# A change to a kernel

A Trainium2 kernel in Tile for eight cores. Each change is traced through the code before it is run; then its result is given, and at the end why.

## The inputs

From the reference program:

~~~python
D_MODEL = 1024
BATCH = 1
SEQ = 1024
DEPTH = 1
D_PLE = 256
RET_HEAD_DIM = 128
RET_WIDTH = D_MODEL // 2
RET_HEADS = RET_WIDTH // RET_HEAD_DIM
RET_CHUNK = 128
RWKV_HEAD_DIM = 64
RWKV_WIDTH = D_MODEL - RET_WIDTH
RWKV_HEADS = RWKV_WIDTH // RWKV_HEAD_DIM
DECAY_LORA = 64
AAA_LORA = 64
GATE_LORA = 128
D_FF = ((8 * D_MODEL + 3 * 256 - 1) // (3 * 256)) * 256
RET_COLS = 4 * RET_WIDTH
RWKV_COLS = 3 * RWKV_WIDTH + DECAY_LORA + AAA_LORA + GATE_LORA
IN_COLS = RET_COLS + RWKV_COLS
NORM_EPS = 1e-6
RET_GN_EPS = 1e-5
RWKV_GN_EPS = 64e-5
kernel_name = "hybrid_retention_rwkv7_parallel_heads"
_first_inputs = setup_float32
_narrow_inputs = setup_float32
~~~

The reference program's inputs, by name, type and shape, before any split over the cores:

~~~text
x: bfloat16 [1, 1024, 1024]
p: bfloat16 [1, 1, 1024, 256]
norm_mix_w: bfloat16 [1, 1024]
w_in: bfloat16 [1, 1024, 3840]
ret_norm_w: bfloat16 [1, 512]
rw_mu: bfloat16 [1, 1792]
rw_w0: bfloat16 [1, 512]
rw_w2: bfloat16 [1, 64, 512]
rw_a0: bfloat16 [1, 512]
rw_a2: bfloat16 [1, 64, 512]
rw_g2: bfloat16 [1, 128, 512]
rw_k_k: bfloat16 [1, 512]
rw_k_a: bfloat16 [1, 512]
rw_r_k: bfloat16 [1, 8, 64]
rw_ln_w: bfloat16 [1, 512]
rw_ln_b: bfloat16 [1, 512]
w_o: bfloat16 [1, 1024, 1024]
norm_ffn_w: bfloat16 [1, 1024]
w_gate: bfloat16 [1, 1024, 2816]
w_up: bfloat16 [1, 1024, 2816]
w_down: bfloat16 [1, 2816, 1024]
norm_ple_w: bfloat16 [1, 1024]
w_ple_gate: bfloat16 [1, 1024, 1024]
w_ple_up: bfloat16 [1, 256, 1024]
final_norm_w: bfloat16 [1024]
~~~

## The kernel

This version passes the check below. Parts that the changes do not touch are left out, as marked.

~~~python
from contextlib import ExitStack
import numpy as np
import ml_dtypes
import concourse.bass as bass
from concourse import mybir
from concourse.libnrt import PhysicalAddress
from concourse.replica_groups import get_dma_mask_from_physical, logical_to_physical_core_id
BF = mybir.dt.bfloat16
F32 = mybir.dt.float32
ALU = mybir.AluOpType
ACT = mybir.ActivationFunctionType
ALL8 = ("core_a", "core_b", "hbm")
GROUPS = [list(range(8))]
LC = 0.5 * float(np.exp(-0.5))
def input_shard_spec():
    return {
        "x": (None, ALL8, None),
        "p": (None, None, ALL8, None),
        "rw_w0": (None, ALL8),
        "rw_a0": (None, ALL8),
        "rw_k_k": (None, ALL8),
        "rw_k_a": (None, ALL8),
# ... lines 23 to 60 left out
def kernel(tc, ins, outs):
    nc = tc.nc
    out = outs[0]
    V, S, G, PE, SP = nc.vector, nc.scalar, nc.gpsimd, nc.tensor, nc.sync
# ... lines 65 to 70 left out
    def mm(o, l, r, start=True, stop=True, skip=False):
        return PE.matmul(o, lhsT=l, rhs=r, start=start, stop=stop, skip_group_check=skip)
    chain = []
    def wdma(o, i, window=2):
        ins_ = SP.dma_start(out=o, in_=i)
        if len(chain) >= window:
            tc.add_manual_dep(
                ins_.ins,
                chain[-window].ins.name,
                mybir.DependencyInfo(mybir.DependencyClass.Sync, mybir.DependencyReason.DATA),
                reason="prefetch window",
            )
        chain.append(ins_)
        return ins_
    wpool = tc.sbuf_pool(name="weights", bufs=1, side="right")
    pool = tc.sbuf_pool(name="keep", bufs=1)
    with wpool as wp, pool as kp, ExitStack() as wu_stack, tc.psum_pool(name="ps1", bufs=1) as pp:
        wg = wp.tile([128, 8, 2816], BF, name="wg")
        wo = wp.tile([128, 8, 1024], BF, name="wo")
        pack = kp.tile([128, 898], BF, name="pack")
        xo = kp.tile([128, 1024], BF, name="xo")
        nmr = kp.tile([8, 128], BF, name="nmr")
        vr = kp.tile([19, 128], BF, name="vr")
        va = kp.tile([6, 128], BF, name="va")
        vecf = kp.tile([128, 40], F32, name="vecf")
        mixT = [kp.tile([128, 4, 128], BF, name=f"mixT{h}") for h in range(2)]
        up = kp.tile([128, 1024], BF, name="up")
        gsb = kp.tile([128, 512], BF, name="gsb")
        ones = kp.tile([128, 128], BF, name="ones")
        mhalf = kp.tile([128, 8], F32, name="mhalf")
        eps = kp.tile([128, 4], F32, name="eps")
        fnw = kp.tile([128, 1024], BF, name="fnw")
# ... lines 103 to 115 left out
        with tc.sbuf_pool(name="p1", bufs=1) as p1, ExitStack() as pm_stack:
            pm = pm_stack.enter_context(tc.sbuf_pool(name="pm", bufs=1, side="right"))
            w5 = pm.tile([128, 8, 128], BF, name="w5")
            w4 = pm.tile([128, 8, 128], BF, name="w4")
            w3 = pm.tile([128, 8, 128], BF, name="w3")
            wq = pm.tile([128, 8, 128], BF, name="wq")
            wk = pm.tile([128, 8, 128], BF, name="wk")
            w5g = p1.tile([128, 8, 128], BF, name="w5g")
            wgate = p1.tile([128, 8, 512], BF, name="wgate")
            trig = pm.tile([128, 1024], BF, name="trig")
            rmask = p1.tile([128, 128], BF, name="rmask")
            rcol = p1.tile([128, 3], F32, name="rcol")
            wa2 = p1.tile([128, 64], BF, name="wa2")
            g2 = p1.tile([128, 512], BF, name="g2")
            po = p1.tile([128, 256], BF, name="po")
            wpu = p1.tile([128, 2, 1024], BF, name="wpu")
            lnw = p1.tile([128, 64], BF, name="lnw")
            lnb = p1.tile([128, 64], BF, name="lnb")
            rnw = p1.tile([128, 512], BF, name="rnw")
# ... lines 135 to 143 left out
            sq0 = pm.tile([128, 1024], BF, name="sq0", tag="e2", bufs=4)
            st = p1.tile([128, 8], F32, name="st")
            S.activation(sq0[:], xo[:], ACT.Square, accum_out=st[:, 0:1])
            def late(o, i):
                S.dma_start(out=o, in_=i)
            def twice(n):
                return vr[n : n + 1, :].rearrange("o (h f) -> o h f", h=2)
            def dup(v):
                return v.unsqueeze(1).broadcast_to([1, 2, 64])
# ... lines 153 to 193 left out
            def wload(dst, src, kn=4, window=2, lo=0, hi=2816):
                for f0 in range(lo, hi, 512):
                    fn = min(512, 2816 - f0)
                    for k in range(0, 8, kn):
                        wdma(dst[:, k : k + kn, f0 : f0 + fn], src[:, k : k + kn, f0 : f0 + fn], window)
            wload(wg, wgr, 4, 3)
            if True:
                def bank(n, b, dt=F32, w=512):
                    return pp.tile([128, w], dt, name=n, tag=f"b{b}", bufs=1)
                class Two:
                    def __init__(self, n, b):
                        self.t = [bank(f"{n}_{h}", b + h) for h in range(2)]
                    def __getitem__(self, idx):
                        p, f = idx
                        h = f.start // 512
                        return self.t[h][p, f.start - 512 * h : f.stop - 512 * h]
                ALLP = slice(0, 128)
                xnA = pm.tile([128, 9, 8, 128], BF, name="xnA")
                V.memset(xnA[:, 0, :, 127:128], 0.0)
                lrA = pm.tile([128, 9, 128], BF, name="lrA")
# ... lines 214 to 216 left out
                xn = pm.tile([128, 1024], BF, name="xn", tag="e2", bufs=4)
# ... lines 218 to 224 left out
                xnO = p1.tile([128, 8, 128], BF, name="xnO")
                lrO = p1.tile([128, 128], BF, name="lrO")
                plr = bank("plr", 2, F32, 128)
                for z in range(2):
                    K = slice(4 * z, 4 * z + 4)
# ... lines 230 to 245 left out
                gw = p1.tile([128, 512], BF, name="gw")
                gth = p1.tile([128, 512], BF, name="gth", tag="s_kn", bufs=1)
# ... lines 248 to 250 left out
                gsum = p1.tile([128, 512], BF, name="gsum")
                S.copy(gsum[:], psg[:])
                pva = bank("pva", 3, BF, 40)
                PE.transpose(pva[:, 0:6], va[:], ident[0:6, 0:6])
                om = p1.tile([128, 10], F32, name="om")
# ... lines 256 to 262 left out
                rkw = p1.tile([128, 2], BF, name="rkw")
                dg = [p1.tile([128, 128], BF, name=f"dg{i}") for i in range(2)]
                def columns():
                    V.tensor_copy(vecf[:, 3:4], pvr[:, 0:1])
                    V.tensor_copy(vecf[:, 7:9], pvr[:, 1:3])
                    V.tensor_scalar(om[:, 3:4], vecf[:, 3:4], -1.0, 1.0, op0=ALU.mult, op1=ALU.add)
                    V.tensor_scalar(om[:, 7:8], vecf[:, 7:8], 0.5, None, op0=ALU.mult)
                    V.tensor_scalar(om[:, 8:9], vecf[:, 7:8], -0.5, 1.0, op0=ALU.mult, op1=ALU.add)
                    V.tensor_scalar(rkw[:], half, vecf[:, 8:9], None, op0=ALU.mult)
                    V.memset(om[0:64, 3:4], 1.0)
                    V.memset(vecf[0:64, 3:4], 0.0)
                prevc = p1.tile([128, 8], BF, name="prevc")
                queue = []
                def fil(n):
                    for _ in range(min(n, len(queue))):
                        queue.pop(0)()
                def proj_one(dst, w, h, k):
                    mm(
                        dst[:].rearrange("p (r t) -> p r t", r=4),
                        w[:, k, 0:128],
                        xnA[:, 1 + 4 * h : 5 + 4 * h, k, :],
                        start=(k == 0),
                        stop=(k == 7),
                    )
                def proj(dst, w, h, ks=range(8)):
                    for k in ks:
                        proj_one(dst, w, h, k)
                def wt(n):
                    return p1.tile([128, 512], BF, name=n, tag="s_" + n, bufs=1)
                def c64(n, tag, bufs=2):
                    return p1.tile([128, 8, 64], BF, name=n, tag=tag, bufs=bufs)
                def flat(t):
                    return t[:].rearrange("p c t -> p (c t)")
                def f32(n):
                    return p1.tile([128, 512], F32, name=n, tag="f", bufs=5)
                def s1(n):
                    return p1.tile([128, 512], BF, name=n, tag="s_" + n, bufs=1)
                t5 = pm.tile([128, 1024], BF, name="t5", tag="e2", bufs=4)
                h5 = pm.tile([128, 1024], BF, name="h5", tag="e2", bufs=4)
                vraw = pm.tile([128, 1026], BF, name="vraw")
# ... lines 303 to 306 left out
                r_ = p1.tile([128, 512], BF, name="r_")
                k_ = p1.tile([128, 512], BF, name="k_")
                vtok = p1.tile([128, 8, 128], BF, name="vtok")
                Wa = p1.tile([128, 8, 128], BF, name="Wa")
                dgg = [p1.tile([128, 128], BF, name=f"dgg{i}") for i in range(2)]
                gdb = p1.tile([128, 128], BF, name="gdb")
                n2 = p1.tile([128, 2, 4], F32, name="n2")
                M2 = p1.tile([128, 8, 64], BF, name="M2")
                onesf = p1.tile([128, 1], F32, name="onesf")
# ... lines 316 to 320 left out
                def q_proj(nm, w, b, k):
# ... lines 322 to 330 left out
                    if k == 7:
                        raw[nm] = pm.tile([128, 512], BF, name="raw" + nm)
                        S.copy(raw[nm][:], psqk[nm][:])
                def products(nm, E):
                    rc = pm.tile([128, 512], BF, name="rc" + nm)
                    rs2 = pm.tile([128, 512], BF, name="rs" + nm)
                    E.tensor_tensor(rc[:], raw[nm][:], trig[:, 0:512], op=ALU.mult)
                    E.tensor_tensor(rs2[:], raw[nm][:], trig[:, 512:1024], op=ALU.mult)
                    rot[nm] = (rc, rs2)
                mine = p1.tile([128, 2, 512], BF, name="mine")
                rr = p1.tile([128, 2, 2, 512], BF, name="rr")
                def rope(n, nm, sc, b):
                    rc, rs2 = rot[nm]
                    pr = bank("pr" + nm, b)
                    mm(pr[:], ident, rc[:], stop=False)
                    mm(pr[:], rotm, rs2[:], start=False)
                    if n:
                        S.activation(mine[:, n, :], pr[:], ACT.Copy, scale=sc)
                    else:
                        V.tensor_scalar(mine[:, n, :], pr[:], sc, None, op0=ALU.mult)
                def chunk(n, c):
                    return rr[:, c // 4, n, (c % 4) * 128 : (c % 4) * 128 + 128]
# ... lines 353 to 370 left out
                def v_tok(g):
                    pv = bank(f"pv{g}", 6 + g)
                    for c in range(4 * g, 4 * g + 4):
                        O = slice((c % 4) * 128, (c % 4) * 128 + 128)
                        mm(pv[:, O], vraw[:, 2 + c * 128 : 130 + c * 128], dg[0][:], stop=False)
                        mm(pv[:, O], vraw[:, 1 + c * 128 : 129 + c * 128], dg[1][:], start=False)
                    S.copy(vtok[:, 4 * g : 4 * g + 4, :].rearrange("p c t -> p (c t)"), pv[:])
                def gd_gate():
                    psd = bank("psd", 0, F32, 132)
                    for k in range(8):
                        mm(psd[:, 1:129], w5g[:, k, :], xnO[:, k, :], start=(k == 0), stop=(k == 7))
                    for k in range(8):
                        mm(psd[:, 0:1], w5g[:, k, :], prevc[:, k : k + 1], start=(k == 0), stop=(k == 7))
                    gdc = p1.tile([128, 130], BF, name="gdc")
                    S.copy(gdc[:, 0:129], psd[:, 0:129])
                    return gdc
                def gd_finish(gdc):
                    psd2 = bank("psd2", 7, F32, 128)
                    mm(psd2[:], dgg[0][:], gdc[:, 1:129], stop=False)
                    mm(psd2[:], dgg[1][:], gdc[:, 0:128], start=False)
                    S.activation(gdb[:], psd2[:], ACT.Tanh, scale=0.5)
                mats = {}
                held = {}
                def masked_mm(nm, lh, rh, g, b):
                    if nm not in mats:
                        mats[nm] = p1.tile([128, 8, 128], BF, name=nm + "T", tag="m_" + nm, bufs=1)
                    psm = held[nm, g] = bank(f"psm{nm}{g}", b)
                    for c in range(4 * g, 4 * g + 4):
                        H, t0 = where(c)
                        T = slice(t0, t0 + 128)
                        mm(psm[:, (c % 4) * 128 : (c % 4) * 128 + 128], lh[H, T], rh[H, T])
                def masked_op(nm, mask, g, split=False):
                    dst, psm = mats[nm], held[nm, g]
                    G4 = slice(4 * g, 4 * g + 4)
                    mb = mask.unsqueeze(1).broadcast_to([128, 4, 128])
                    if split:
                        S.copy(dst[:, G4].rearrange("p c t -> p (c t)"), psm[:])
                        G.tensor_tensor(dst[:, G4], dst[:, G4], mb, op=ALU.mult)
                    else:
                        V.tensor_tensor(dst[:, G4], psm[:].rearrange("p (c t) -> p c t", c=4), mb, op=ALU.mult)
                def masked(nm, lh, rh, mask, g, b):
                    masked_mm(nm, lh, rh, g, b)
                    masked_op(nm, mask, g)
                def low_block(X21):
                    p21 = bank("p21", 0, BF)
                    for c in range(8):
                        PE.transpose(p21[0:64, c * 64 : c * 64 + 64], X21[P2, c, :], ident[P2, P2])
                    S.copy(XT12[0:64].rearrange("p c t -> p (c t)"), p21[0:64, :])
                def w_keys():
                    pta = bank("pta", 5, BF)
                    for j in range(4):
                        PE.transpose(pta[:, j * 128 : (j + 1) * 128], at[:, j * 128 : (j + 1) * 128], ident)
                    V.tensor_tensor(
                        Wa[:, :, 0:64].rearrange("p (g j) f -> p g j f", g=2),
                        pta[:].rearrange("p (j g f) -> p g j f", j=4, g=2),
                        n2[:].unsqueeze(3).broadcast_to([128, 2, 4, 64]),
                        op=ALU.mult,
                    )
                def w_values():
                    psq = bank("psq0", 5)
                    for c in range(8):
                        mm(psq[:, c * 64 : (c + 1) * 64], mats["ak"][:, c, :], vtok[:, c, 64:128])
                    for g in range(2):
                        G4 = slice(4 * g, 4 * g + 4)
                        V.tensor_tensor(Wa[:, G4, 64:128], psq[:, 256 * g : 256 * g + 256].rearrange("p (c f) -> p c f", c=4), n2b[:, G4], op=ALU.mult)
                def tokens(nm, src, b):
                    ptt = bank("pt" + nm, b, BF)
                    for j in range(4):
                        PE.transpose(ptt[:, j * 128 : (j + 1) * 128], src[:, j * 128 : (j + 1) * 128], ident)
                    mats[nm] = ptt
                def tokens_keep(nm):
                    tk = p1.tile([128, 4, 128], BF, name=nm)
                    S.copy(tk[:].rearrange("p j f -> p (j f)"), mats[nm][:])
                    mats[nm] = tk
                def where(c):
                    g, j = divmod(c, 4)
                    return slice(64 * g, 64 * g + 64), j * 128
                def block_mm(dst, lh, rh, start=True):
                    for c in range(8):
                        for b in range(2):
                            B = slice(64 * b, 64 * b + 64)
                            mm(dst[B, c * 64 : c * 64 + 64], lh[B, c, :], rh[B, c, :], start=start, skip=not start)
# ... lines 453 to 455 left out
                def shift5(h):
                    C = slice(h * 512, (h + 1) * 512)
                    if h == 0:
                        V.tensor_scalar(t5[:, C], lrf[:, 128 + 512 * h : 640 + 512 * h], om[:, 1:2], None, op0=ALU.mult)
                    V.tensor_scalar(h5[:, C], lrf[:, 127 + 512 * h : 639 + 512 * h], vecf[:, 1:2], None, op0=ALU.mult)
                    V.tensor_tensor(h5[:, C], h5[:, C], t5[:, C], op=ALU.add)
                    S.activation(h5[0:64, C], h5[0:64, C], ACT.Tanh)
                def scale4(s, h):
                    P, H = slice(64 * s, 64 * s + 64), slice(64 * h, 64 * h + 64)
                    S.activation(t4[s][H, :], ps4[h][P, :], ACT.Copy, scale=om[P, 0:1])
                def shift4(s, h):
                    P, H = slice(64 * s, 64 * s + 64), slice(64 * h, 64 * h + 64)
                    hh = (r_, k_)[s]
                    if h == 0:
                        V.tensor_copy(hh[H, 0:1], t4[s][H, 0:1])
                    else:
                        V.scalar_tensor_tensor(hh[H, 0:1], ps4[0][P, 511:512], vecf[P, 0:1], t4[s][H, 0:1], op0=ALU.mult, op1=ALU.add)
                    V.scalar_tensor_tensor(hh[H, 1:512], ps4[h][P, 0:511], vecf[P, 0:1], t4[s][H, 1:512], op0=ALU.mult, op1=ALU.add)
                def lora(h):
                    H = slice(64 * h, 64 * h + 64)
                    mm(psz[H, :], wa2[0:64, :], h5[0:64, h * 512 : (h + 1) * 512])
                    mm(psa[H, :], wa2[64:128, :], h5[64:128, h * 512 : (h + 1) * 512])
# ... lines 478 to 496 left out
                cmid = p1.tile([128, 5], F32, name="cmid")
                V.tensor_tensor_scan(gcum[:], thz[:], onesf[:].broadcast_to([128, 512]), 0.0, op0=ALU.add, op1=ALU.add)
                V.tensor_copy(cmid[:, 0:4].unsqueeze(2), gv[:, :, 63:64])
                V.tensor_tensor(gc[:].rearrange("p (j t) -> p j t", j=4), gv, cmid[:, 0:4].unsqueeze(2).broadcast_to([128, 4, 128]), op=ALU.subtract)
                scale4(1, 0)
                shift4(1, 0)
# ... lines 503 to 535 left out
                V.tensor_tensor(M2[:], gtc.unsqueeze(1).broadcast_to([128, 8, 64]), n2b, op=ALU.mult)
                P2 = slice(64, 128)
                X = c64("x0", "X")
                psx = [bank(f"psx{g}", 4 + g) for g in range(2)]
                for g in range(2):
                    for c in range(4 * g, 4 * g + 4):
                        H, t0 = where(c)
                        for b in range(2):
                            T = slice(t0 + 64 * b, t0 + 64 * b + 64)
                            mm(psx[g][64 * b : 64 * b + 64, (c % 4) * 64 : (c % 4) * 64 + 64], at[H, T], bt[H, T])
                for g in range(2):
                    G4 = slice(4 * g, 4 * g + 4)
                    V.tensor_tensor(X[:, G4], psx[g][:, 0:256].rearrange("p (c t) -> p c t", c=4), M2[:, G4], op=ALU.mult)
                for h in range(2):
                    S.copy(vraw[:, 2 + h * 512 : 514 + h * 512], ps3[h][:])
                fil(6)
                pxt = bank("pxt", 5, BF)
                for c in range(8):
                    for b in range(2):
                        B = slice(64 * b, 64 * b + 64)
                        PE.transpose(pxt[B, c * 64 : c * 64 + 64], X[B, c, :], ident[B, B])
                XT = c64("xt0", "XT")
                S.copy(flat(XT), pxt[:])
                shift4(0, 0)
                shift4(0, 1)
                TT = c64("tt0", "TT")
# ... lines 562 to 567 left out
                for lev in range(1, 6):
# ... lines 569 to 571 left out
                    if lev < 5:
                        block_mm(psXT, X, XT)
                        XTn = c64(f"xt{lev}", "XT")
                        S.copy(flat(XTn), psXT[:])
                        XT = XTn
                    if lev == 1:
                        mm(psT[:], ident, flat(TT), skip=True)
                    else:
                        block_mm(psT, X, TT, start=False)
                        TT = c64(f"tt{lev - 1}", "TT")
                        S.copy(flat(TT), psT[:])
                    X = Xn
                    if lev == 1:
# ... lines 585 to 599 left out
                    elif lev == 4:
                        v_tok(1)
                        for g in range(2):
                            G4 = slice(4 * g, 4 * g + 4)
                            V.tensor_tensor(X21[P2, G4], ps21[g][P2, :].rearrange("p (c t) -> p c t", c=4), n2b[P2, G4], op=ALU.mult)
                    else:
# ... lines 606 to 610 left out
                TT = c64("tt5", "TT")
                S.copy(flat(TT), psT[:])
                pn2 = bank("pn2", 7, F32, 16)
                for j in range(4):
# ... lines 615 to 617 left out
                bv = p1.tile([128, 8, 64], BF, name="bv", tag="s_ta", bufs=1)
                sb = p1.tile([128, 2, 4], F32, name="sb")
# ... lines 620 to 623 left out
                yra = p1.tile([128, 8, 64], BF, name="yra")
                yr = p1.tile([128, 8, 64], BF, name="yr", tag="s_Gi", bufs=1)
                rktok = p1.tile([128, 8, 128], BF, name="rktok")
                Rf = p1.tile([128, 8, 64], F32, name="Rf", tag="f", bufs=5)
                Rb = p1.tile([128, 8, 64], BF, name="Rb", tag="s_Gp", bufs=1)
                sm = p1.tile([128, 8, 128], BF, name="sm")
                def ret_tokens(b):
                    pk = bank("pk", b, BF, 1024)
                    for c in range(8):
                        PE.transpose(pk[:, c * 128 : (c + 1) * 128], chunk(0, c), ident)
                    mats["pk"] = pk
                def ret_update():
                    psU = bank("psU", 4)
                    for c in range(7):
                        mm(psU[:, c * 64 : (c + 1) * 64], rktok[:, c, :], vtok[:, c, 0:64])
                    return psU
                def ret_state(c):
                    if c == 0:
                        V.tensor_copy(Rf[:, 1, :], psU[:, 0:64])
                    else:
                        V.scalar_tensor_tensor(Rf[:, c + 1, :], Rf[:, c, :], rcol[:, 2:3], psU[:, c * 64 : (c + 1) * 64], op0=ALU.mult, op1=ALU.add)
                def ret_scores(g):
                    pss[g] = bank(f"pss{g}", g)
                    for j in range(4):
                        mm(pss[g][:, j * 128 : (j + 1) * 128], chunk(0, 4 * g + j), chunk(1, 4 * g + j))
                def ret_mask(g):
                    G4 = slice(4 * g, 4 * g + 4)
                    mb = rmask[:].unsqueeze(1).broadcast_to([128, 4, 128])
                    V.tensor_tensor(sm[:, G4], sm[:, G4], mb, op=ALU.mult)
                pss = {}
                def ret_out():
                    psR = bank("psR", 0)
                    for c in range(8):
                        O = slice(c * 64, (c + 1) * 64)
                        mm(psR[:, O], sm[:, c, :], vtok[:, c, 0:64], stop=(c == 0))
                        if c > 0:
                            mm(psR[:, O], chunk(1, c), Rb[:, c, :], start=False)
                    S.activation(flat(yr), psR[:], ACT.Copy, scale=rcol[:, 1:2])
                pT = p1.tile([128, 256], BF, name="pT")
                def rwkv_gate():
                    psg2 = bank("psg2", 1)
                    mm(psg2[:], gdb[:], g2[:], stop=False)
                    mm(psg2[:], ones[:], g2[:], start=False)
                    mats["g"] = psg2
                def ple_in():
                    ptp = bank("ptp", 7, BF, 256)
                    for k in range(2):
                        PE.transpose(ptp[:, k * 128 : (k + 1) * 128], po[:, k * 128 : (k + 1) * 128], ident)
                    S.copy(pT[:], ptp[:])
                def ple_up(h):
                    psu = bank(f"psu{h}", (7, 2)[h])
                    for k in range(2):
                        mm(psu[:], pT[:, k * 128 : (k + 1) * 128], wpu[:, k, h * 512 : (h + 1) * 512], start=(k == 0), stop=(k == 1))
                    mats["u", h] = psu
                def ple_keep(h):
                    S.activation(up[:, h * 512 : h * 512 + 512], mats["u", h][:], ACT.Copy, scale=0.5)
                W = Wa
                R2 = p1.tile([128, 8, 128], BF, name="R2", tag="m_ak", bufs=1)
                L1, L2 = slice(0, 64), slice(64, 128)
                pw = Two("pw", 2)
                def split_copy(dst, src, P):
                    V.tensor_copy(dst[P, 0:4, :].rearrange("p c f -> p (c f)"), src[P, 0:512])
                    S.copy(dst[P, 4:8, :].rearrange("p c f -> p (c f)"), src[P, 512:1024])
                for c in range(8):
                    mm(pw[L1, c * 128 : (c + 1) * 128], TT[L1, c, :], W[L1, c, :])
                split_copy(W, pw, L1)
                ph = p1.tile([64, 12], F32, name="ph")
                V.tensor_tensor(ph[0:64, 0:3], cmid[0:64, 1:4], cmid[0:64, 0:3], op=ALU.subtract)
                V.tensor_tensor(ph[0:64, 8:9], gcum[0:64, 511:512], cmid[0:64, 3:4], op=ALU.subtract)
                V.tensor_copy(ph[0:64, 9:10], cmid[64:128, 0:1])
                V.tensor_tensor(ph[0:64, 3:4], ph[0:64, 8:9], ph[0:64, 9:10], op=ALU.add)
                V.tensor_tensor(ph[0:64, 4:7], cmid[64:128, 1:4], cmid[64:128, 0:3], op=ALU.subtract)
                S.activation(ph[0:64, 0:7], ph[0:64, 0:7], ACT.Exp, scale=-LC)
                tokens("bk", bt, 0)
                fil(1)
                pw2 = Two("pw2", 4)
                for c in range(8):
                    mm(pw2[L2, c * 128 : (c + 1) * 128], XT12[:, c, :], W[:, c, :])
                split_copy(R2, pw2, L2)
                tokens_keep("bk")
                tokens("kk", kt, 7)
                fil(1)
                for c in range(8):
                    mm(pw[L2, c * 128 : (c + 1) * 128], TT[L2, c, :], R2[L2, c, :])
                split_copy(W, pw, L2)
                tokens_keep("kk")
                masked_mm("rb", bt, rt, 0, 6)
                masked_op("rb", le, 0)
                btok, ktok = mats["bk"], mats["kk"]
                fil(1)
                HT = p1.tile([64, 8, 128], BF, name="HT")
                MT = p1.tile([64, 8, 64], BF, name="MT", tag="s_Gf", bufs=1)
                mv = p1.tile([128, 8, 2], F32, name="mv")
                ysb = p1.tile([128, 8, 64], BF, name="ysb", tag="s_am", bufs=1)
                rs = p1.tile([128, 8], F32, name="rs")
                nb = p1.tile([128, 8], F32, name="nb")
                psM = bank("psM", 5)
                for c in range(8):
                    g, j = divmod(c, 4)
                    mm(psM[0:64, c * 64 : (c + 1) * 64], W[:, c, 0:64], btok[:, j, 64 * g : 64 * g + 64], stop=False)
                    mm(psM[0:64, c * 64 : (c + 1) * 64], sel0, sel0, start=False)
                V.tensor_copy(MT[:].rearrange("p c f -> p (c f)"), psM[0:64, :])
                psS = bank("psS", 2)
                psY = {}
                def ys(c):
                    return psY[c // 4][:, (c % 4) * 64 : (c % 4) * 64 + 64]
                for c in range(8):
                    g, j = divmod(c, 4)
                    O = slice(c * 64, (c + 1) * 64)
                    mm(psS[0:64, O], btok[:, j, 64 * g : 64 * g + 64], W[:, c, 64:128], start=(c == 0), skip=True)
                    mm(psS[0:64, O], ktok[:, j, 64 * g : 64 * g + 64], vtok[:, c, 64:128], start=False, skip=True)
                rbT = mats["rb"]
                psH = {}
                def h_out(g):
                    psH[g] = bank(f"psH{g}", (6, 1)[g])
                    mm(psH[g][0:64, :], sel1 if g else sel0, rt[:], skip=True)
                    for c in range(4 * g, 4 * g + 4):
                        mm(psH[g][0:64, (c % 4) * 128 : (c % 4) * 128 + 128], W[:, c, 0:64], rbT[:, c, :], start=False, skip=True)
                    S.copy(HT[:, 4 * g : 4 * g + 4, :].rearrange("p j t -> p (j t)"), psH[g][0:64, :])
                def stats(cs, between=None):
                    bs = {}
                    for c in cs:
                        bs[c] = p1.tile([128, 6], F32, name=f"bs{c}", tag="bs", bufs=4)
                        V.bn_stats(bs[c][:], ys(c))
                        if between:
                            between(c)
                    for c in cs:
                        V.bn_aggr(mv[:, c, :], bs[c][:])
                def scales(g):
                    Q = slice(4 * g, 4 * g + 4)
                    V.tensor_scalar(nb[:, Q], mv[:, Q, 1], 64e-5, None, op0=ALU.add)
                    G.tensor_tensor(rs[:, Q], nb[:, Q], mhalf[:, 0:4], op=ALU.pow)
                ymid = p1.tile([128, 4, 64], F32, name="ymid")
                def normalise(cs):
                    Q = slice(cs[0], cs[-1] + 1)
                    V.scalar_tensor_tensor(nb[:, Q], mv[:, Q, 0], -1.0, rs[:, Q], op0=ALU.mult, op1=ALU.mult)
                    yield
                    for c in cs:
                        S.activation(ysb[:, c, :], ys(c), ACT.Identity, scale=rs[:, c : c + 1], bias=nb[:, c : c + 1])
                def affine(Q):
                    n = Q.stop - Q.start
                    V.tensor_tensor(ysb[:, Q], ysb[:, Q], lnw[:].unsqueeze(1).broadcast_to([128, n, 64]), op=ALU.mult)
                    V.tensor_tensor(ysb[:, Q], ysb[:, Q], bv[:, Q], op=ALU.add)
                px = []
                def pxs(f):
                    return px[f // 4][:, (f % 4) * 128 : (f % 4) * 128 + 128]
                def resid(fs):
                    for f in fs:
                        if f % 4 == 0:
                            px.append(bank(f"px{f // 4}", 6 + f // 4))
                        mm(pxs(f), xo[:, f * 128 : (f + 1) * 128], ident, start=(f % 4 == 0), skip=True)
                def centre(c):
                    V.scalar_tensor_tensor(ymid[:, c - 4, :], ys(c), mv[:, c, 0:1], lnw[:], op0=ALU.subtract, op1=ALU.mult)
                def rescale(c):
                    V.scalar_tensor_tensor(ysb[:, c, :], ymid[:, c - 4, :], rs[:, c : c + 1], bv[:, c, :], op0=ALU.mult, op1=ALU.add)
                states = {}
                def step(c):
                    O = slice(c * 64, (c + 1) * 64)
                    Sc = p1.tile([64, 64], BF, name=f"S{c}", tag="Sc", bufs=7)
                    V.tensor_scalar(Sc[:], psS[0:64, (c - 1) * 64 : c * 64], ph[0:64, c - 1 : c], None, op0=ALU.mult)
                    if c < 7:
                        mm(psS[0:64, O], MT[:, c, :], Sc[:], start=False, skip=True)
                    states[c] = Sc
                def y_own(c):
                    mm(ys(c), rbT[:, c, :], W[:, c, 64:128], start=(c % 4 == 0), skip=True)
                    mm(ys(c), mats["rk"][:, c, :], vtok[:, c, 64:128], start=False, skip=True)
                def y_state(c):
                    mm(ys(c), HT[:, c, :], states[c][:], start=False, skip=True)
                S.activation(st[:, 7:8], mhalf[:, 0:1], ACT.Silu)
                gdc = gd_gate()
                fil(8)
                step(1)
                ret_tokens(4)
                S.activation(flat(rktok), mats["pk"][:], ACT.Copy, scale=rcol[:, 0:1])
                step(2)
                products("q", V)
                ple_in()
                step(3)
                rope(1, "q", 1.0, 1)
                swap_halves(1)
                step(4)
                psU = ret_update()
                masked_mm("rb", bt, rt, 1, 5)
                step(5)
                ret_state(0)
                ret_state(1)
                masked_mm("rk", kt, rt, 1, 3)
                masked_op("rk", le, 1, True)
                step(6)
                ret_state(2)
                masked_op("rb", le, 1)
                ple_up(0)
                ple_keep(0)
                masked_mm("rk", kt, rt, 0, 0)
                step(7)
                ret_state(3)
                ret_state(4)
                masked_op("rk", le, 0)
                h_out(0)
                h_out(1)
                ret_state(5)
                ret_state(6)
                S.copy(Rb[:, 1:8, :], Rf[:, 1:8, :])
                pm_stack.close()
                wup = wu_stack.enter_context(tc.sbuf_pool(name="wupool", bufs=1, side="right", reuse_waits="tile"))
                wu = wup.tile([128, 8, 2816], BF, name="wu")
                for k, window in zip(range(0, 8, 2), (2, 2, 3, 4)):
                    wdma(wu[:, k : k + 2, 0:512], wur[:, k : k + 2, 0:512], window)
                wload(wu, wur, 2, 4, 512, 1536)
                wu_box.append(wu)
                psY[0], psY[1] = bank("psY0", 3), bank("psY1", 5)
                for c in range(4):
                    y_own(c)
                for c in range(1, 4):
                    y_state(c)
                for c in range(4, 8):
                    y_own(c)
                for c in range(4, 8):
                    y_state(c)
                stats(range(4))
                scales(0)
                ret_scores(0)
                ret_scores(1)
                for g in range(2):
                    S.copy(sm[:, 4 * g : 4 * g + 4].rearrange("p c t -> p (c t)"), pss[g][:])
                gd_finish(gdc)
                rwkv_gate()
                psgl = bank("psgl", 4)
                for k in range(6, 8):
                    mm(psgl[:], xnO[:, k, :], wgate[:, k, :], start=(k == 6), stop=False)
                stats(range(4, 8))
                scales(1)
                centre(5)
                centre(6)
                for _ in normalise(range(0, 4)):
                    centre(7)
                    ret_mask(0)
                    ret_mask(1)
                for _ in normalise(range(4, 5)):
                    pass
                resid(range(1))
                ret_out()
                S.activation(gsb[:], mats["g"][:], ACT.Copy, scale=0.5)
                pvn = bank("pvn", 0, BF, 40)
                PE.transpose(pvn[:, 0:19], vr[:], ident[0:19, 0:19])
                mm(psgl[:], ident, gsum[:], start=False)
                S.activation(gth[:], psgl[:], ACT.Silu)
                S.activation(st[:, 6:7], mhalf[:, 0:1], ACT.Sqrt, scale=-1.0)
                for c in (5, 6, 7):
                    rescale(c)
                affine(slice(0, 5))
                resid(range(1, 8))
                ple_up(1)
                yw = p1.tile([128, 8, 64], BF, name="yw", tag="s_m_", bufs=1)
                with tc.collective(replica_groups=GROUPS, shared_outs=[yra[:], yw[:]], sems=2) as cc:
                    inc1 = cc.remote_dma_broadcast_einops(yw[:], ysb[:], remote_sem=cc.sems[1], rearrange="R p S f -> S p R f")
                    inc0 = cc.remote_dma_broadcast_einops(yra[:], yr[:], remote_sem=cc.sems[0], rearrange="R p S f -> S p R f")
                    cc.wait_inc(cc.sems[1], inc1, acquire=[yw[:]])
                    cc.wait_inc(cc.sems[0], inc0, acquire=[yra[:]])
                yv = yra[:].rearrange("p (n e) f -> p n (e f)", n=4)
                mr = p1.tile([128, 512], BF, name="mr", tag="s_kt", bufs=1)
                mvr = p1.tile([128, 4, 2], F32, name="mvr")
                br = [p1.tile([128, 6], F32, name=f"br{n}", tag="br", bufs=4) for n in range(4)]
                mw = p1.tile([128, 512], BF, name="mw", tag="s_bt", bufs=1)
                V.tensor_tensor(mw[:], yw[:].rearrange("p r f -> p (r f)"), gsb[:], op=ALU.mult)
                G.tensor_tensor(gw[:], gth[:], rnw[:], op=ALU.mult)
                pmw = bank("pmw", 1, BF)
                for n in range(4):
                    PE.transpose(pmw[:, n * 128 : (n + 1) * 128], mw[:, n * 128 : (n + 1) * 128], ident)
                for n in range(4):
                    if n > 1:
                        cut = slice(2 * n - 4, 2 * n - 2)
                        V.tensor_copy(mixT[1][:, cut].rearrange("p n t -> p (n t)"), pmw[:, 256 * n - 512 : 256 * n - 256])
                    V.bn_stats(br[n][:], yv[:, n, :])
                for n in range(4):
                    V.bn_aggr(mvr[:, n, :], br[n][:])
                rsr = p1.tile([128, 4], F32, name="rsr")
                S.activation(rsr[:], mvr[:, :, 1], ACT.Sqrt, bias=eps[:, 2:3])
                S.copy(vecf[:, 24:40], pvn[:, 3:19])
                mc = p1.tile([128, 2, 128], F32, name="mc", tag="f", bufs=5)
                for n in range(2):
                    V.scalar_tensor_tensor(mc[:, n], yv[:, n, :], mvr[:, n, 0:1], gw[:, n * 128 : n * 128 + 128], op0=ALU.subtract, op1=ALU.mult)
                V.reciprocal(rsr[:], rsr[:])
                S.activation(mr[:, 0:128], mc[:, 0], ACT.Copy, scale=rsr[:, 0:1])
                for n in (2, 3):
                    V.tensor_scalar(mr[:, n * 128 : (n + 1) * 128], yv[:, n, :], mvr[:, n, 0:1], rsr[:, n : n + 1], op0=ALU.subtract, op1=ALU.mult)
                S.activation(mr[:, 128:256], mc[:, 1], ACT.Copy, scale=rsr[:, 1:2])
                ple_keep(1)
                V.tensor_tensor(mr[:, 256:512], mr[:, 256:512], gw[:, 256:512], op=ALU.mult)
                def w_out(ks, halves=(0, 1)):
                    for h in halves:
                        for k in ks:
                            for f in range(4 * h, 4 * h + 4):
                                mm(pxs(f), wo[:, k, f * 128 : (f + 1) * 128], mixT[k // 4][:, k % 4, :], start=False, skip=True)
                w_out(range(4, 7))
                pmr = bank("pmr", 5, BF)
                for n in range(4):
                    PE.transpose(pmr[:, n * 128 : (n + 1) * 128], mr[:, n * 128 : (n + 1) * 128], ident)
                for z, copy in enumerate((V.tensor_copy, V.tensor_copy)):
                    copy(mixT[0][:, 2 * z : 2 * z + 2].rearrange("p n t -> p (n t)"), pmr[:, 256 * z : 256 * z + 256])
                w_out(range(7, 8))
                w_out(range(4), (0,))
                manual.close()
        with tc.sbuf_pool(name="p2", bufs=1, reuse_waits="tile") as p2:
            wdn = [p2.tile([128, 2, 1024], BF, name=f"wdn{k}") for k in range(11)]
            wpg = p2.tile([128, 8, 1024], BF, name="wpg")
            wdr = ins["w_down"][0].rearrange("(k p) f -> p k f", p=128)
            def dload(ks):
                for k in ks:
                    wdma(wdn[k][:], wdr[:, 2 * k : 2 * k + 2], 4)
            with tc.manual_schedule(engines={mybir.EngineType.SP}):
                dload(range(0, 2))
                wload(wu_box[0], wur, 4, 3, 1536, 2048)
                dload(range(2, 4))
                wload(wu_box[0], wur, 4, 3, 2048, 2560)
                dload(range(4, 6))
                wload(wu_box[0], wur, 4, 3, 2560, 2816)
                dload(range(6, 11))
                wpr = ins["w_ple_gate"][0].rearrange("(k p) f -> p k f", p=128)
                for k in range(0, 8, 2):
                    wdma(wpg[:, k : k + 2], wpr[:, k : k + 2], 4)
                wdma(fnw[:], ins["final_norm_w"].rearrange("(o d) -> o d", o=1).partition_broadcast(128))
            w_out(range(4), (1,))
            def norm_scaled(name, c0):
                t = p2.tile([128, 8, 128], BF, name=name)
                s = p2.tile([128, 8, 128], BF, name=name + "sq", tag="sq", bufs=1)
                for b in range(2):
                    B = slice(4 * b, 4 * b + 4)
                    V.tensor_tensor(t[:, B, :], px[b][:].rearrange("p (f t) -> p f t", f=4), vecf[:, c0 + 4 * b : c0 + 4 * b + 4].unsqueeze(2).broadcast_to([128, 4, 128]), op=ALU.mult)
                    S.activation(s[:, B, :].rearrange("p f t -> p (f t)"), px[b][:], ACT.Square)
                return t, s
            xf, sf = norm_scaled("xf", 24)
            sA = p2.tile([128, 4, 128], F32, name="sA", tag="tg", bufs=2)
            sB = p2.tile([128, 128], BF, name="sB")
            V.tensor_tensor(sA[:], sf[:, 0:4], sf[:, 4:8], op=ALU.add)
            V.tensor_tensor(sA[:, 0:2], sA[:, 0:2], sA[:, 2:4], op=ALU.add)
            V.tensor_tensor(sB[:], sA[:, 0], sA[:, 1], op=ALU.add)
            rF = p2.tile([128, 128], F32, name="rF")
            hT = [p2.tile([128, 4, 128], BF, name=f"hT{i}") for i in range(6)]
            def down(k, fs=range(8)):
                for f in fs:
                    mm(pxs(f), wdn[k // 2][:, k % 2, f * 128 : (f + 1) * 128], hT[k // 4][:, k % 4, :], start=False, skip=True)
            prev = []
            for f0 in range(0, 22, 4):
                nb = min(4, 22 - f0)
                z = 2 * ((f0 // 4) % 2)
                pg, pu = (bank(f"{n}{f0}", z + i)[:].rearrange("p (b t) -> p b t", b=4) for i, n in enumerate(("pg", "pu")))
                for dst, w in ((pg, wg), (pu, wu_box[0])):
                    for q in ((range(4), range(4, 8)) if f0 == 0 else (range(8),)):
                        for b in range(nb):
                            for k in q:
                                c = slice((f0 + b) * 128, (f0 + b + 1) * 128)
                                if f0 == 0:
                                    mm(dst[:, b, :], w[:, k, c], xf[:, k, :], start=(k == 0 and b == 0), stop=(k == 7), skip=True)
                                else:
                                    mm(dst[:, b, :], w[:, k, c], xf[:, k, :], start=(k == 0), stop=(k == 7))
                if f0 == 0:
                    pss = bank("pssum", 4, F32, 128)
                    mm(pss[:], ones[:], sB[:])
                    S.activation(rF[:], pss[:], ACT.Sqrt, scale=1.0 / 1024, bias=eps[:, 0:1])
                    V.reciprocal(rF[:], rF[:])
                rb = rF[:].unsqueeze(1).broadcast_to([128, nb, 128])
                tg = p2.tile([128, 4, 128], F32, name=f"tg{f0}", tag="tg", bufs=2)
                sg = p2.tile([128, 4, 128], BF, name=f"sg{f0}", tag="sg", bufs=2)
                tu = p2.tile([128, 4, 128], BF, name=f"tu{f0}", tag="tu", bufs=2)
                V.tensor_tensor(tg[:, 0:nb], pg[:, 0:nb], rb, op=ALU.mult)
                S.activation(sg[:, 0:nb], tg[:, 0:nb], ACT.Silu)
                V.tensor_tensor(tu[:, 0:nb], pu[:, 0:nb], rb, op=ALU.mult)
                V.tensor_tensor(hT[f0 // 4][:, 0:nb], tu[:, 0:nb], sg[:, 0:nb], op=ALU.mult)
                for k in prev:
                    down(k)
                prev = list(range(f0, f0 + nb))
            xps = [bank(f"xps{h}", 4 + h) for h in range(2)]
            for h in range(2):
                for k in prev:
                    down(k, range(4 * h, 4 * h + 4))
            xp, sp = norm_scaled("xp", 32)
            x2b = p2.tile([128, 8, 128], BF, name="x2b")
            for b in range(2):
                S.copy(x2b[:, 4 * b : 4 * b + 4, :].rearrange("p f t -> p (f t)"), px[b][:])
            pcol = bank("pcol", 2, F32, 2)
            rr2 = p2.tile([128, 4], F32, name="rr2")
            x2u = [p2.tile([128, 512], F32, name=f"x2u{h}", tag="tg", bufs=2) for h in range(2)]
            s3 = p2.tile([128, 6], F32, name="s3")
            cols = ((0, 512, 0), (512, 384, 1), (896, 128, 3))
            pgp = [bank(f"pgp{c0}", b, F32, n) for c0, n, b in cols]
            def gate(z, ks):
                c0, n, _ = cols[z]
                for k in ks:
                    mm(pgp[z][:], xp[:, k, :], wpg[:, k, c0 : c0 + n], start=(k == 0), stop=(k == 7))
            tail = ExitStack()
            tail.enter_context(tc.manual_schedule(engines={mybir.EngineType.PE, mybir.EngineType.Activation, mybir.EngineType.DVE}))
            for h in range(2):
                mm(xps[h][:], ident, up[:, h * 512 : h * 512 + 512], skip=True)
            for z in range(3):
                gate(z, range(4))
            for k in range(8):
                mm(pcol[:, 0:1], sp[:, k, :], ones[:, 0:1], start=(k == 0), stop=(k == 7))
            gate(0, range(4, 8))
            for k in range(8):
                mm(xps[k // 4][:, (k % 4) * 128 : (k % 4) * 128 + 128], x2b[:, k, :], ident, start=False, skip=True)
            gate(1, range(4, 8))
            gate(2, range(4, 8))
            V.tensor_scalar(rr2[:, 0:1], pcol[:, 0:1], 1.0 / 1024, 1e-6, op0=ALU.mult, op1=ALU.add)
            G.tensor_tensor(rr2[:, 1:2], rr2[:, 0:1], mhalf[:, 0:1], op=ALU.pow)
            V.tensor_scalar(rr2[:, 2:3], rr2[:, 1:2], 0.5, None, op0=ALU.mult)
            ths = [p2.tile([128, n], BF, name=f"th{z}") for z, (_, n, _) in enumerate(cols)]
            xcol = [xps[c0 // 512][:, c0 % 512 : c0 % 512 + n] for c0, n, _ in cols]
            def sigm(z):
                S.activation(ths[z][:], pgp[z][:], ACT.Tanh, scale=rr2[:, 2:3])
            def add(z):
                c0, n, _ = cols[z]
                V.tensor_tensor(ths[z][:], ths[z][:], up[:, c0 : c0 + n], op=ALU.mult)
                mm(xcol[z], ident, ths[z][:], start=False, skip=True)
            def square(z):
                S.activation(ths[z][:], xcol[z], ACT.Square, scale=1.0 / 32, accum_out=s3[:, z : z + 1])
            for z in range(3):
                sigm(z)
            for z in range(3):
                add(z)
            for z in range(3):
                square(z)
            V.tensor_tensor(x2u[0][:], xps[0][:], fnw[:, 0:512], op=ALU.mult)
            V.tensor_tensor(s3[:, 3:4], s3[:, 0:1], s3[:, 1:2], op=ALU.add)
            V.scalar_tensor_tensor(s3[:, 4:5], s3[:, 2:3], 1e-6, s3[:, 3:4], op0=ALU.add, op1=ALU.add)
            G.tensor_tensor(s3[:, 5:6], s3[:, 4:5], mhalf[:, 0:1], op=ALU.pow)
            V.tensor_tensor(x2u[1][:], xps[1][:], fnw[:, 512:1024], op=ALU.mult)
            yo = p2.tile([128, 1024], BF, name="yo")
            V.tensor_scalar(yo[:, 0:512], x2u[0][:], s3[:, 5:6], None, op0=ALU.mult)
            S.activation(yo[:, 640:1024], x2u[1][:, 128:512], ACT.Copy, scale=s3[:, 5:6])
            V.tensor_scalar(yo[:, 512:640], x2u[1][:, 0:128], s3[:, 5:6], None, op0=ALU.mult)
            tail.close()
            wv = wo[:]
            outv = out[0].rearrange("(c p) d -> p c d", p=128)
            pieces = [slice(a, b) for a, b in zip((0, 20, 40, 62, 84, 106), (20, 40, 62, 84, 106, 128))]
            with tc.collective(replica_groups=GROUPS, shared_outs=[wo[:]], sems=6) as cc:
                for arm in tc.SwitchCoreId([mybir.EngineType.Pool]):
                    rank = arm.logical % 8
                    root = logical_to_physical_core_id(arm.logical - rank, arm.node_id_4)
                    rpa = PhysicalAddress.from_phys(root)
                    if rank:
                        mask = get_dma_mask_from_physical(arm.pa.phys, root)
                        for z, C in enumerate(pieces):
                            cc.remote_dma(wv[C, rank], yo[C], remote_sem=cc.sems[z], pid=rpa.pnc, routing_id=rpa.rid, dma_engine_mask=mask)
                    else:
                        cc.wait_entry_barrier(synchronizes=[wo[:]])
                        total = sum(
                            bin(get_dma_mask_from_physical(logical_to_physical_core_id(arm.logical + r, arm.node_id_4), root)).count("1")
                            for r in range(1, 8)
                        )
                        for z, C in enumerate(pieces):
                            cc.wait_inc(cc.sems[z], total, acquire=[wv[C, 1:8]])
            with tc.If(pid == 0):
                SP.dma_start(out=outv[:, 0, :], in_=yo[:])
                for C in pieces:
                    SP.dma_start(out=outv[C, 1:8], in_=wv[C, 1:8])
~~~

## The check

Each version is built for the chip and then run in the instruction-level simulator with its race detector on. The run must end, and the outputs must be finite and agree with the reference within bounds. A version can fail by a data race, a semaphore race, a deadlock, NaN or inf, wrong values, a read of memory that it has not written, or a refusal by the build. The simulator fills memory that was never written with NaN and refuses most reads of bytes that still belong to an earlier tile. Tile gives a tile its slot at its first write; tiles of one tag take their slots in the order in which the code first writes them, while other ready work may be reordered; a deadlock over slots is found when the kernel is built.

## Change 1, to the kernel above

~~~diff
--- before.py
+++ after.py
@@ -900,16 +900,16 @@
                 rsr = p1.tile([128, 4], F32, name="rsr")
                 S.activation(rsr[:], mvr[:, :, 1], ACT.Sqrt, bias=eps[:, 2:3])
                 S.copy(vecf[:, 24:40], pvn[:, 3:19])
-                mc = p1.tile([128, 2, 128], F32, name="mc", tag="f", bufs=5)
-                for n in range(2):
-                    V.scalar_tensor_tensor(mc[:, n], yv[:, n, :], mvr[:, n, 0:1], gw[:, n * 128 : n * 128 + 128], op0=ALU.subtract, op1=ALU.mult)
+                mc = p1.tile([128, 3, 128], F32, name="mc", tag="f", bufs=5)
+                for n, eng in ((0, G), (1, G), (2, V)):
+                    eng.scalar_tensor_tensor(mc[:, n], yv[:, n, :], mvr[:, n, 0:1], gw[:, n * 128 : n * 128 + 128], op0=ALU.subtract, op1=ALU.mult)
                 V.reciprocal(rsr[:], rsr[:])
                 S.activation(mr[:, 0:128], mc[:, 0], ACT.Copy, scale=rsr[:, 0:1])
-                for n in (2, 3):
-                    V.tensor_scalar(mr[:, n * 128 : (n + 1) * 128], yv[:, n, :], mvr[:, n, 0:1], rsr[:, n : n + 1], op0=ALU.subtract, op1=ALU.mult)
+                V.tensor_scalar(mr[:, 384:512], yv[:, 3, :], mvr[:, 3, 0:1], rsr[:, 3:4], op0=ALU.subtract, op1=ALU.mult)
+                V.tensor_scalar(mr[:, 256:384], mc[:, 2], rsr[:, 2:3], None, op0=ALU.mult)
                 S.activation(mr[:, 128:256], mc[:, 1], ACT.Copy, scale=rsr[:, 1:2])
                 ple_keep(1)
-                V.tensor_tensor(mr[:, 256:512], mr[:, 256:512], gw[:, 256:512], op=ALU.mult)
+                V.tensor_tensor(mr[:, 384:512], mr[:, 384:512], gw[:, 384:512], op=ALU.mult)
                 def w_out(ks, halves=(0, 1)):
                     for h in halves:
                         for k in ks:
~~~

### Trace

1. The diff, in order.
- `mc` grows from `[128, 2, 128]` to `[128, 3, 128]` F32 under tag `"f"`, `bufs=5`.
- The first loop now covers n = 0, 1 on `G` and n = 2 on `V`. It reads `yv`, `mvr`, `gw` and writes `mc[:, n]`.
- The `(2, 3)` loop is gone. Block 3 keeps the old `tensor_scalar` form; block 2 becomes `mc[:, 2]` times `rsr[:, 2:3]`.
- The gate multiply on `mr` shrinks from columns 256:512 to 384:512.
- No PSUM bank, semaphore or matmul changes.

2. Does the larger `mc` overflow its slot? It needs 3 × 128 × 4 = 1536 bytes per partition. The same tag holds `f32(n)` tiles of 512 × 4 = 2048 bytes and `Rf` of 8 × 64 × 4 = 2048 bytes. A tag's slot has the size of its largest tile, so the pool does not grow. The question closes on `Rf = p1.tile([128, 8, 64], F32, name="Rf", tag="f", bufs=5)`.

3. Does moving the first write of `mc` to Pool disturb slot order? `Rf` is first written in `ret_state(0)`, long before the collective, and `mc` stays the last visible tile of the tag in `p1`. Any earlier occupant's readers stand before it in the code, and the new writer waits for that release. The Pool queue at that point holds the collective and `G.tensor_tensor(gw[:], gth[:], rnw[:], op=ALU.mult)`. Neither needs `mc`, so no circular wait appears.

4. Are all `mr` columns still written with the right value? Let d_n = yv_n − mean_n.
- n = 0: `mc[:, 0]` = d_0·gw_0; ScalarE scales by `rsr[:, 0:1]` into 0:128.
- n = 1: the same into 128:256.
- n = 2: `gw[:, 256:384]` goes into `mc[:, 2]`; the second instruction applies `rsr[:, 2:3]` and writes 256:384.
- n = 3: `mr[:, 384:512]` gets d_3·rsr_3, then `gw[:, 384:512]` in the shortened multiply.

Every column gets mean, scale and gate exactly once. Block 2 would be gated twice if the old 256:512 multiply had stayed; the line `mr[:, 384:512], mr[:, 384:512], gw[:, 384:512]` closes that.

5. Are the new reads ordered? `mvr` comes from the four `V.bn_aggr` calls. `yv` views `yra`, whose arrival is taken by `cc.wait_inc(cc.sems[0], inc0, acquire=[yra[:]])`. `gw` comes from the preceding Pool multiply. The Trainium skill's GPSIMD page warns that consecutive Pool instructions are no barrier between Q7 cores when one reads partitions another core wrote. Here `gw` and the new operands all run over partitions 0 to 127, so core k reads only partitions 16k..16k+15 that it wrote itself. Tile also tracks the read after write on `gw`, the cross-engine reads of `mvr`, and the ScalarE reads of `mc[:, 0]` and `mc[:, 1]`.

6. Can the queues lock? A manual schedule is open here (`manual.close()` follows), and its opening line is left out. In code order, VectorE finishes `bn_aggr`, does `mc[:, 2]`, then `V.reciprocal(rsr[:], rsr[:])` after ScalarE's Sqrt. Pool needs only `mvr`, `yra`, `gw`. ScalarE then waits for Pool and for the reciprocal. Pool waits on no later ScalarE or VectorE work, so the graph has no cycle. `vecf` and `ple_keep(1)` only come later on ScalarE.

7. Is the Pool instruction legal? Its operands are `mc`, `yv`, `mvr` and `gw`, all SBUF tiles, so the ban on PSUM for GpSimd is met. All start at partition 0; the fp32 scalar is `[128, 1]`; subtract and mult are plain arithmetic. The remaining question is whether `scalar_tensor_tensor` exists on Pool: every printed Pool arithmetic call is `tensor_tensor`, and all other uses of this form are on VectorE. The skill names `tensor_tensor`, `memset`, `tensor_copy` and `iota` for GpSimd and does not say whether this form is accepted. The point stays open as a build risk, not a finding.

8. Does contention with VectorE matter? `mc[:, 2]` has two SBUF inputs, and the Pool instructions read SBUF. By the skill's SBUF page one side blocks for the port pair, which costs time and changes no data. VectorE's two inputs share start partition 0, so the different-quadrant hang does not arise.

9. Weighing. Values, columns, slot size and ordering close. The riskiest new access is Pool's read of `gw` and `yv`, closed by Tile's tracking of the read after write on `gw` and by `acquire=[yra[:]]`. The one open fault is a build refusal of the Pool opcode, which no printed line shows. The forecast is a pass, with refusal by the build as the main alternative.

Verdict before the run: it passes the check (chance of passing: 57 in 100).

### Result

The version was refused by the build.

~~~text
ValueError: I-4321: Engine Pool is invalid for TensorScalarPtr instruction. Must be DVE. A scalar_tensor_tensor runs only on the Vector engine (DVE), and the compiler refuses the program. Use nc.vector.scalar_tensor_tensor
~~~

## Trying a fix

Step 7 left this open: I-4321 refuses `TensorScalarPtr` on Pool, the `eng.scalar_tensor_tensor` line with `eng` equal to `G` for n = 0, 1. No other printed line repeats it. Pool must get the subtraction and the gating as `tensor_tensor`, a form it already runs, with the mean broadcast.

~~~diff
--- before.py
+++ after.py
@@ -902,6 +902,7 @@
                 S.copy(vecf[:, 24:40], pvn[:, 3:19])
                 mc = p1.tile([128, 3, 128], F32, name="mc", tag="f", bufs=5)
-                for n, eng in ((0, G), (1, G), (2, V)):
-                    eng.scalar_tensor_tensor(mc[:, n], yv[:, n, :], mvr[:, n, 0:1], gw[:, n * 128 : n * 128 + 128], op0=ALU.subtract, op1=ALU.mult)
+                G.tensor_tensor(mc[:, 0:2], yv[:, 0:2, :], mvr[:, 0:2, 0:1].broadcast_to([128, 2, 128]), op=ALU.subtract)
+                G.tensor_tensor(mc[:, 0:2], mc[:, 0:2], gw[:, 0:256].rearrange("p (n f) -> p n f", n=2), op=ALU.mult)
+                V.scalar_tensor_tensor(mc[:, 2], yv[:, 2, :], mvr[:, 2, 0:1], gw[:, 256:384], op0=ALU.subtract, op1=ALU.mult)
                 V.reciprocal(rsr[:], rsr[:])
                 S.activation(mr[:, 0:128], mc[:, 0], ACT.Copy, scale=rsr[:, 0:1])
~~~

The two Pool instructions compute (yv - mean) * gw for blocks 0 and 1 in F32, and block 2 keeps its fused form on VectorE. Tile orders the in-place multiply and the ScalarE reads. The slot need stays 1536 of 2048 bytes. What remains is Pool's acceptance of a BF16 operand beside an F32 one with a step of 0, and a slot or order fault hidden by the refusal. Both look unlikely. Chance of passing: 86 in 100.

The patched version passed the check.

The run confirms that the build accepts both Pool `tensor_tensor` instructions, the first with an F32 mean broadcast beside BF16 data, and that the outputs agree with the reference; the patched version was not run on a chip. The patch cures the fault. It keeps blocks 0 and 1 on Pool and block 2 on VectorE, and gives up only the fused form on Pool: a subtraction and a multiply, each over both blocks, replace one fused instruction per block.

## Why change 1 failed

The rule that decides the case is that a `scalar_tensor_tensor` runs only on the Vector engine; it comes from the build's message. Operands, shapes, memories and order play no part. Before the change, `for n in range(2):` called the form on `V` for both blocks, and the Pool arithmetic printed was all `tensor_tensor`, so the refused pairing of form and engine did not occur.

On a chip. The build refuses this version, so no program exists and nothing reaches a chip.

The trace in hindsight. Step 7 went wrong. It put the right question, "whether `scalar_tensor_tensor` exists on Pool", then filed it as "a build risk, not a finding", and step 9 forecast a pass over it. Before that it counted "subtract and mult are plain arithmetic" as support, though legality belongs to the instruction form and not only to its ALU operations.

The printed code gave no support for the new pairing. Every other `scalar_tensor_tensor`, in `shift4`, `ret_state`, `normalise`, `centre`, `rescale` and the tail, is called on `V`. Every Pool arithmetic call printed, in `masked_op`, `scales`, the `gw` multiply and the tail, is `G.tensor_tensor`. That pattern does not prove the rule, but it should have lowered the forecast below even odds.

The sizes in step 2 and the accounting of the columns in step 4 hold. The patched version keeps the enlarged `mc` and the same split of the columns, and it passed. Step 6 has a slip in order: `S.copy(vecf[:, 24:40], pvn[:, 3:19])` stands before ScalarE's first read of `mc`, not after it. It needs nothing from Pool, so it adds no cycle.

To carry over. When a change moves an instruction to another engine, check that the engine accepts that instruction form, not just its operands and ALU operations: `scalar_tensor_tensor` is refused on Pool and belongs on the Vector engine.
